# A change to a kernel

A Trainium2 kernel in Tile for eight cores. Each change is traced through the code before it is run; then its result is given, and at the end why.

## The inputs

From the reference program:

~~~python
D_MODEL = 1024
BATCH = 1
SEQ = 2048
DEPTH = 2
CHUNK = 64
Q_BLOCK = 128
CONV_K = 4
EPS = 1e-6
GLA_HEADS = 4
GLA_DK = 64
GLA_DV = 128
GLA_QK = GLA_HEADS * GLA_DK
GLA_WIDTH = GLA_HEADS * GLA_DV
GLA_GATE_RANK = 16
GLA_GATE_TEMP = 16.0
DIFF_HEADS = 4
DIFF_DH = 64
DIFF_DV = 2 * DIFF_DH
DIFF_QK = DIFF_HEADS * 2 * DIFF_DH
DIFF_WIDTH = DIFF_HEADS * DIFF_DV
MIX_WIDTH = GLA_WIDTH + DIFF_WIDTH
GLA_CONV_WIDTH = 2 * GLA_QK + GLA_WIDTH
SPLIT_SIZES = (GLA_QK, GLA_QK, GLA_WIDTH, GLA_GATE_RANK, GLA_WIDTH,
               DIFF_QK, DIFF_QK, DIFF_WIDTH, DIFF_WIDTH)
IN_WIDTH = 2 * GLA_QK + 2 * GLA_WIDTH + GLA_GATE_RANK + 2 * DIFF_QK + 2 * DIFF_WIDTH
kernel_name = "hybrid_gla_diffattn_adaln_trunk"
_drawn_inputs = setup_float32
def setup_float32(seed: int = 0) -> dict:
    key = jax.random.key(0)
    ks = jax.random.split(key, 18)
    f32 = jnp.float32
    L, D = DEPTH, D_MODEL
    n = lambda k, s, sc: (jax.random.normal(k, s, f32) * sc)
    return {
        "x": n(ks[0], (BATCH, SEQ, D), 1.0),
        "c": n(ks[1], (BATCH, D), 1.0),
        "w_ada": n(ks[2], (L, D, 3 * D), 0.5 * D ** -0.5),
        "b_ada": n(ks[3], (L, 3 * D), 0.02),
        "norm_g": 1.0 + n(ks[4], (L, D), 0.02),
        "w_in": n(ks[5], (L, D, IN_WIDTH), D ** -0.5),
        "conv_w": n(ks[6], (L, CONV_K, GLA_CONV_WIDTH), CONV_K ** -0.5),
        "w_gk": n(ks[7], (L, GLA_GATE_RANK, GLA_QK), GLA_GATE_RANK ** -0.5),
        "b_gk": n(ks[8], (L, GLA_QK), 0.1),
        "gla_norm_g": 1.0 + n(ks[9], (L, GLA_DV), 0.02),
        "qn_g": 1.0 + n(ks[10], (L, DIFF_DH), 0.02),
        "kn_g": 1.0 + n(ks[11], (L, DIFF_DH), 0.02),
        "lam_q1": n(ks[12], (L, DIFF_DH), 0.1),
        "lam_k1": n(ks[13], (L, DIFF_DH), 0.1),
        "lam_q2": n(ks[14], (L, DIFF_DH), 0.1),
        "lam_k2": n(ks[15], (L, DIFF_DH), 0.1),
        "diff_norm_g": 1.0 + n(ks[16], (L, DIFF_DV), 0.02),
        "w_out": n(ks[17], (L, MIX_WIDTH, D), MIX_WIDTH ** -0.5),
    }
def setup_float32(seed=0):
    import zlib
    import numpy as np
    out = dict(_drawn_inputs(seed))
    spreads = {}
    factors = {'b_ada': 2.755,
     'norm_g': 8.0,
     'w_gk': 3.956,
     'b_gk': 8.0,
     'gla_norm_g': 8.0,
     'qn_g': 8.0,
     'kn_g': 8.0,
     'lam_q1': 8.0,
     'lam_k1': 8.0,
     'lam_q2': 8.0,
     'lam_k2': 8.0,
     'diff_norm_g': 8.0}
    for name, (base, spread) in spreads.items():
        noise = np.random.default_rng([zlib.crc32(name.encode()), seed]).standard_normal(out[name].shape)
        drawn = base * np.exp(spread * noise) if base else spread * noise
        out[name] = __import__('jax').numpy.asarray(drawn.astype(out[name].dtype))
    for name, factor in factors.items():
        out[name] = (out[name] * factor).astype(out[name].dtype)
    return out
def setup_inputs():
    return {k: jnp.asarray(v).astype(jnp.bfloat16) for k, v in setup_float32(0).items()}
~~~

## The kernel

This version passes the check below. Parts that the changes do not touch are left out, as marked.

~~~python
import math
import numpy as np
import concourse.bass as bass
from concourse import mybir
F32, BF16, F16 = mybir.dt.float32, mybir.dt.bfloat16, mybir.dt.float16
AF = mybir.ActivationFunctionType
# ... lines 7 to 12 stand in the diff
    return {
        "x": (None, eight, None),
        "w_ada": (None, None, eight),
        "b_ada": (None, eight),
    }
def _tables():
    ident = np.eye(128, dtype=np.float32)
    t = np.arange(128)
    same = (t[:, None] // 64) == (t[None, :] // 64)
# ... lines 22 to 26 left out
    per = np.zeros((8, 128, 256 + 8), np.float32)
    for r in range(8):
        s = r % 2
        for half in range(2):
            last = 64 * (2 * s + half + 1)
# ... lines 32 to 34 left out
    ind = np.zeros((128, 128), np.float32)
# ... lines 36 to 39 left out
def kernel(tc, ins, outs):
    nc = tc.nc
    V, A, P, T = nc.vector, nc.scalar, nc.gpsimd, nc.tensor
    common_np, per_np, ind_np = _tables()
    common_d = nc.inline_tensor(common_np, name="common_tab")
    per_d = nc.inline_tensor(per_np, name="percore_tab")
    ind_d = nc.inline_tensor(ind_np, name="ind_tab")
    from contextlib import ExitStack
    with ExitStack() as es:
        pool = lambda n, b, **k: es.enter_context(tc.sbuf_pool(name=n, bufs=b, **k))
        cst = pool("cst", 1)
        wp = pool("wp", 1)
        lay = pool("lay", 1)
        wk = pool("wk", 2)
        sm = pool("sm", 4)
        psS = es.enter_context(tc.psum_pool(name="psS", bufs=2))
# ... lines 56 to 62 stand in the diff
            return ap1d.unsqueeze(0).broadcast_to([128, n])
        T128 = lambda n: slice(n * 128, (n + 1) * 128)
# ... lines 65 to 71 stand in the diff
        nc.sync.dma_start(out=rows[0:8], in_=ins["c"][0].rearrange("(k p) -> k p", p=128))
        nc.scalar.dma_start(out=xb[:, 0], in_=ins["x"][0][0:128, :])
        nc.sync.dma_start(out=rows[8:14], in_=ins["b_ada"].rearrange("l (j p) -> (l j) p", p=128))
        nc.scalar.dma_start(out=xb[:, 1], in_=ins["x"][0][128:256, :])
        nc.sync.dma_start(out=rows[14:30], in_=ins["norm_g"].rearrange("l (k p) -> (l k) p", p=128))
        nc.sync.dma_start(out=common[:], in_=common_d[:, :])
        nc.sync.dma_start(out=wada[0][:], in_=ins["w_ada"][0].rearrange("(k p) c -> p k c", p=128))
# ... lines 79 to 94 stand in the diff
            t = cst.tile([128, 2, w], BF16, name=n + "_b")
            nc.sync.dma_start(out=t[:].rearrange("p l d -> p (l d)"), in_=ins[n][:, :].rearrange("l d -> (l d)").unsqueeze(0).broadcast_to([128, 2 * w]))
            gts[n] = t
# ... lines 98 to 116 stand in the diff
        ident16 = cst.tile([128, 128], F16, name="ident16")
        V.tensor_copy(ident16[:], ident)
        suf16 = cst.tile([128, 130], F16, name="suf16")
        V.tensor_copy(suf16[:], common[:, 128:258])
        negh = cst.tile([128, 16], F32, name="negh")
        V.memset(negh[:], -0.5)
        def psm(dt=F32):
            return psM.tile([128, 512], dt, name="mm", tag="mm")
        def psb():
            return psS.tile([128, 1024], F32, name="S")
# ... lines 127 to 135 left out
        ngT = prm[:, 14:30].rearrange("p (l k) -> p l k", l=2)
# ... lines 137 to 141 left out
        mods = {}
        def do_mod(l):
            ps = psm()
            for j in range(3):
                for k in range(8):
                    T.matmul(ps[:, j:j + 1], lhsT=wada[l][:, k, T128(j)], rhs=cact[:, k:k + 1], start=(k == 0), stop=(k == 7))
            m = cst.tile([128, 3], F32, name=f"modm{l}")
            V.tensor_tensor(m[:], ps[:, 0:3], badaT[:, l, :], op=OP.add)
            every = cst.tile([128, 8, 3], F32, name=f"mode{l}")
# ... lines 151 to 167 stand in the diff
            rs = sm.tile([128, 1], F32, name="rs")
            if halves == 2:
                P.tensor_tensor(ss[:, 0:1], ss[:, 0:1], ss[:, 1:2], op=OP.add)
            rsqrt(rs[:], ss[:, 0:1], 1.0 / 1024, EPS)
            xn = wk.tile([128, 1024], F32, name="xn", tag=f"P{a}")
            V.tensor_scalar(xn[:], src[:, a, :], rs[:], None, op0=OP.mult)
            return xn
        def xn_T(xn):
            ps = psb()
            for k in range(8):
                T.transpose(ps[:, T128(k)], xn[:, T128(k)], ident)
# ... lines 179 to 185 stand in the diff
        def new_hT():
            return lay.tile([128, 2, 8, 128], F16, name="hT", tag="hT")
        maskb = cst.tile([128, 256], BF16, name="maskb")
        ind = cst.tile([128, 128], BF16, name="ind")
        cw = cst.tile([128, 64], F32, name="cw")
        msk = percore[:, 256:264]
        do_mod(0)
        xns = [norm_x(xb, a) for a in range(2)]
        xps = [xn_T(xns[a]) for a in range(2)]
# ... lines 195 to 210 stand in the diff
            mine = lay.tile([128, 8, 640], F16, name="mine", tag="mine")
            qn = lay.tile([128, 2, 512], F16, name="qn", tag="qn")
            kn = lay.tile([128, 2, 512], F16, name="kn", tag="kn")
            mv = mine[:].rearrange("p (h s) f -> p h s f", s=2)
            def proj(ci, a, out):
                for k in range(8):
                    T.matmul(out, lhsT=hT[:, a, k, :], rhs=win[ci][:, k, :], start=(k == 0), stop=(k == 7))
            def qknorm(ci, a, ps):
                sq = wk.tile([128, 512], F32, name="sq", tag="t2k", bufs=3)
# ... lines 220 to 224 left out
                pv = ps.rearrange("p (g d) -> p g d", d=64)
# ... lines 226 to 233 left out
            def qk_T(ci, a):
                src = kn if ci == DK else qn
                ps = psm(F16)
                for h in range(4):
                    T.transpose(ps[:, T128(h)], src[:, a, T128(h)], ident16[:])
                pv = ps[:].rearrange("p (h f) -> p h f", h=4)
                if ci == DK:
                    A.copy(mv[:, :, 0, T128(a)], pv)
                    V.tensor_copy(mv[:, :, 1, T128(a)], pv)
# ... lines 243 to 251 stand in the diff
            def u_proj(c2):
                ps = psm()
                for cc_ in range(2):
                    ct = c2 * 2 + cc_
                    wt = win[GQK] if ct < 4 else win[GV]
                    for k in range(8):
                        T.matmul(ps[:, cc_ * 256:(cc_ + 1) * 256], lhsT=wt[:, k, T128(ct % 4)], rhs=hT[:, :, k, :], start=(k == 0), stop=(k == 7))
                A.copy(uT[:, c2 * 2:c2 * 2 + 2, 3:259], ps[:].rearrange("p (c t) -> p c t", c=2))
            for ci in (DK, DQ):
# ... lines 261 to 264 left out
            v_proj(0)
            qk_T(DK, 0)
            v_proj(1)
            qk_T(DK, 1)
            u_proj(0)
            qk_T(DQ, 0)
            u_proj(1)
            qk_T(DQ, 1)
            E = lay.tile([128, 8, 640], F16, name="E", tag="E")
# ... lines 274 to 280 stand in the diff
            V.tensor_copy(halo_s[:], uT[:, :, 256:259])
            halo = lay.tile([128, 9, 24], F16, name="halo", tag="halo")
            V.memset(halo[:, 0, :], 0.0)
            with tc.collective(replica_groups=GROUPS, shared_outs=[halo[:, 1:9, :]], sems=1, stream="halo") as cc:
# ... lines 285 to 291 stand in the diff
                    P.tensor_tensor(dg[:, j, t * 4:(t + 1) * 4], ident16[:].unsqueeze(1).broadcast_to([128, 4, 128]),
                                    cw[:, l * 32 + j * 8 + t * 4:l * 32 + j * 8 + t * 4 + 4].unsqueeze(2).broadcast_to([128, 4, 128]), op=OP.mult)
            if l == 0:
                for a in range(2):
                    P.tensor_copy(xf[:, a, :], xb[:, a, :])
            lt = sm.tile([128, 2, 64], F32, name="lt", bufs=1)
            for j in range(2):
                P.tensor_tensor(lt[:, j, :], gts[f"lam_q{j + 1}"][:, l, :], gts[f"lam_k{j + 1}"][:, l, :], op=OP.mult)
            ld = sm.tile([128, 2], F32, name="ld")
# ... lines 301 to 303 left out
            nlam = cst.tile([128, 1], F32, name=f"nlam{l}")
            V.tensor_scalar(nlam[:], le[:, 1:2], le[:, 0:1], lam_init, op0=OP.subtract, op1=OP.subtract)
            ogs = lay.tile([128, 2, 128], F32, name="ogs", tag="ogs")
            P.tensor_scalar(ogs[:, 0], gts["gla_norm_g"][:, l, :], 0.5, None, op0=OP.mult)
            P.tensor_scalar(ogs[:, 1], gts["diff_norm_g"][:, l, :], 0.5 * (1.0 - lam_init), None, op0=OP.mult)
            if l == 0:
                V.tensor_copy(maskb[:], percore[:, 0:256])
                V.tensor_copy(ind[:], indf[:])
            def silu2_ps(out, ps_ap, n):
                e = wk.tile([128, 512], F32, name="sile", tag="t2k", bufs=3)
                A.activation(e[:, 0:n], ps_ap, AF.Tanh, scale=0.5)
# ... lines 315 to 320 stand in the diff
            qT = lay.tile([128, 2, 256], F16, name="qT", tag="qT")
            kd = lay.tile([128, 2, 256], F16, name="kd", tag="kd")
            ks = lay.tile([128, 2, 256], F16, name="ks", tag="ks")
            vv = lay.tile([128, 2, 512], F16, name="vv", tag="vv")
            st = lay.tile([128, 2, 4, 128], F32, name="st", tag="st")
# ... lines 326 to 332 stand in the diff
                ps = psm()
                for k in range(8):
                    T.matmul(ps[0:16, 0:256], lhsT=win[GLR][:, k, :], rhs=hT[:, :, k, :], start=(k == 0), stop=(k == 7))
                V.tensor_copy(glrT[0:16, :], ps[0:16, 0:256])
                return glrT
            def gate2(glrT):
                gx = psm()
                for a in range(2):
                    T.matmul(gx[:, a * 256:(a + 1) * 256], lhsT=glrT[:, T128(a)], rhs=gkwA[:, l, :], start=True, stop=True)
                gab = wk.tile([128, 512], F32, name="gab", tag="t2k", bufs=3)
                A.activation(gab[:], gx[:], AF.Abs)
                A.activation(gab[:], gab[:], AF.Exp, scale=-1.0)
                A.activation(gab[:], gab[:], AF.Ln, bias=1.0)
                V.scalar_tensor_tensor(ls[:].rearrange("p a c -> p (a c)"), gx[:], 0.0, gab[:], op0=OP.min, op1=OP.subtract)
            def gate3():
                sfx = psm()
                for a in range(2):
                    T.matmul(sfx[:, a * 256:(a + 1) * 256], lhsT=suf16[:, 0:128], rhs=ls[:, a, :], start=True, stop=True)
                A.activation(dec[:].rearrange("p a c -> p (a c)"), sfx[:], AF.Exp, scale=1.0 / 16)
                bend = psm()
                for pp in range(2):
                    for a in range(2):
                        T.matmul(bend[:, pp * 4 + a * 2:pp * 4 + a * 2 + 2], lhsT=ls[:, a, T128(pp)],
                                 rhs=suf16[:, 128:130], start=True, stop=True)
                A.activation(an[:].rearrange("p a c -> p (a c)"), bend[:, 0:8], AF.Exp, scale=1.0 / 16)
                P.tensor_copy(acum[:, :, 0], an[:, :, 0])
# ... lines 359 to 370 stand in the diff
                    for ct in range(2):
                        for j in range(4):
                            T.matmul(ps[:, a * 256 + ct * 128:a * 256 + (ct + 1) * 128], lhsT=uT[:, 2 + ct, a * 128 + j:a * 128 + j + 128],
                                     rhs=dg[:, j, 2 + ct, :], start=(j == 0), stop=(j == 3))
                silu2_ps(ks[:].rearrange("p a c -> p (a c)"), ps[:], 512)
                V.tensor_tensor(kd[:], ks[:], dec[:], op=OP.mult)
            def conv_v(a):
                ps = psm()
                for ct in range(4):
                    for j in range(4):
                        T.matmul(ps[:, T128(ct)], lhsT=uT[:, 4 + ct, a * 128 + j:a * 128 + j + 128], rhs=dg[:, j, 4 + ct, :],
                                 start=(j == 0), stop=(j == 3))
                silu2_ps(vv[:, a, :], ps[:], 512)
            def states(a):
                for c in range(2):
# ... lines 386 to 393 left out
                    for pp in range(2):
                        u = ps[:, T128(pp)]
                        if n == 0:
                            V.tensor_copy(st[:, pp, 0, :], u)
                        else:
                            V.scalar_tensor_tensor(st[:, pp, n, :], st[:, pp, n - 1, :], an[:, pp, n:n + 1], u, op0=OP.mult, op1=OP.add)
            def state_ag():
                gs = lay.tile([128, 258], F32, name="gs", tag="ks")
                V.tensor_copy(gs[:, 0:256].rearrange("p (a f) -> p a f", a=2), st[:, :, 3, :])
                V.tensor_copy(gs[:, 256:258], acum[:, :, 3])
                gr = lay.tile([128, 8, 258], F32, name="gr", tag="dgr")
# ... lines 405 to 433 stand in the diff
                z = wk.tile([128, 512], F32, name="zs", tag="t2k", bufs=3)
                silu2_ps(z[:], ps[:], 512)
                P.tensor_tensor(G[:, bi, a, :].rearrange("p (h f) -> p h f", h=4), z[:].rearrange("p (h f) -> p h f", h=4),
                                ogs[:, bi, :].unsqueeze(1).broadcast_to([128, 4, 128]), op=OP.mult)
            def gate_bc(hlf):
                ps = psm()
                for j in range(4):
                    tt = 16 + hlf * 4 + j
                    T.matmul(ps[:, T128(j)], lhsT=mf[:, tt:tt + 1].broadcast_to([128, 128]), rhs=ident, start=True, stop=True)
                A.copy(gb[:, hlf * 512:(hlf + 1) * 512], ps[:])
            def gla_out(a, hh):
                ps = psm()
                for pp in range(2):
                    for c in range(2):
                        T.matmul(ps[c * 64:(c + 1) * 64, T128(pp)],
                                 lhsT=qT[hh * 64:(hh + 1) * 64, pp, a * 128 + c * 64:a * 128 + (c + 1) * 64],
                                 rhs=s16[hh * 64:(hh + 1) * 64, pp, a * 2 + c, :], start=True, stop=True)
                sq = wk.tile([128, 512], F32, name="sq", tag="t2k", bufs=3)
                ss = sm.tile([128, 2], F32, name="ss4")
                for pp in range(2):
                    A.activation(sq[:, T128(pp)], ps[:, T128(pp)], AF.Square, accum_out=ss[:, pp:pp + 1])
                rs = sm.tile([128, 2], F32, name="rs4")
                rsqrt(rs[:], ss[:], 1.0 / 128, 4096.0 * EPS)
                for pp in range(2):
                    h = pp * 2 + hh
                    V.scalar_tensor_tensor(mix[:, 0, a, T128(h)], ps[:, T128(pp)], rs[:, pp:pp + 1], G[:, 0, a, T128(h)], op0=OP.mult, op1=OP.mult)
            def mix_T(bi, a):
                pt = psm(F16)
                for h in range(4):
                    T.transpose(pt[:, T128(h)], mix[:, bi, a, T128(h)], ident16[:])
# ... lines 464 to 510 stand in the diff
                nb = (i + 1) * 2
                n4 = min(4, nb - b4)
                pa = psm()
                for j in range(n4):
                    b = b4 + j
                    T.matmul(pa[:, T128(j)], lhsT=d["P"][0][:, T128(b)], rhs=ident16[:], start=True, stop=False)
# ... lines 517 to 523 stand in the diff
                return (i, b4, at)
            def av(g):
                i, b4, at = g
                d = tl_[i]
                nb = (i + 1) * 2
                if b4 == 0:
                    d["po"] = psO.tile([128, 128], F32, name="O")
                po = d["po"][:]
                for j in range(min(4, nb - b4)):
# ... lines 533 to 535 left out
                if b4 + 4 >= nb:
                    ob = wk.tile([128, 128], F32, name="ob")
                    V.tensor_copy(ob[:], po)
                    sq = wk.tile([128, 128], F16, name="sqo", bufs=1)
                    so = sm.tile([128, 1], F32, name="so")
                    A.activation(sq[:], ob[:], AF.Square, accum_out=so[:])
                    ro = sm.tile([128, 1], F32, name="ro")
                    rsqrt(ro[:], so[:], 1.0 / 128, d["el"][:])
                    V.tensor_scalar(osend[:, i, :], ob[:], ro[:], None, op0=OP.mult)
            def f_states():
                states(0)
# ... lines 547 to 603 stand in the diff
                                G[:, 1, a, :].rearrange("p (h f) -> p h f", h=4), op=OP.mult)
            for a in range(2):
                mix_T(1, a)
            if l == 1:
                xo = lay.tile([128, 2, 1024], BF16, name="xo", tag="E")
            xns = []
            for a in range(2):
                outp(a, 4, yps[a])
                for hlf in range(2):
                    hs = slice(hlf * 512, (hlf + 1) * 512)
                    yt = wk.tile([128, 512], F32, name="yt", tag="t2k", bufs=3)
                    V.tensor_tensor(yt[:], yps[a][:, hs], gb[:, hs], op=OP.mult)
                    if l == 0:
                        V.tensor_tensor(xf[:, a, hs], xf[:, a, hs], yt[:], op=OP.add)
                    else:
                        V.tensor_tensor(xo[:, a, hs], xf[:, a, hs], yt[:], op=OP.add)
                        yr = wp.tile([128, 8, 512], BF16, name=f"yr{a}{hlf}", tag=f"win{a * 2 + hlf}")
# ... lines 621 to 627 stand in the diff
            if l == 0:
                mod_g1(1)
                xps = [xn_T(xns[a]) for a in range(2)]
# ... lines 631 to 633 stand in the diff
~~~

## The check

Each version is built for the chip and then run in the instruction-level simulator with its race detector on. The run must end, and the outputs must be finite and agree with the reference within bounds. A version can fail by a data race, a semaphore race, a deadlock, NaN or inf, wrong values, a read of memory that it has not written, or a refusal by the build. The simulator fills memory that was never written with NaN and refuses most reads of bytes that still belong to an earlier tile. Tile gives a tile its slot at its first write; tiles of one tag take their slots in the order in which the code first writes them, while other ready work may be reordered; a deadlock over slots is found when the kernel is built. The race detector takes semaphore waits and drains, with what follows from them, as order. Queue order serves between TensorE's matmuls and transposes, except in the row-tile case below; on another engine it does not order a compute instruction's write after an earlier compute instruction's read, whatever the distance. It also counts as data races, when nothing orders them, two engines on one PSUM bank and 32-partition quadrant, reads included; two matmuls from different row tiles of one tiling mode into one bank and quadrant; and two Pool instructions in which different Q7 cores both read or both write the same 16 partitions, the cores being counted from each operand's start partition. A wait on an engine's compute instruction covers its earlier compute instructions. Most reads of SBUF or PSUM bytes last written under another tensor's name are refused, padding included.

## Change 1, to the kernel above

~~~diff
--- before.py
+++ after.py
@@ -7,6 +7,11 @@
 OP = mybir.AluOpType
 AX = mybir.AxisListType
 EPS = 1e-6
+NSB = 6
+LAG = 3
+PACE = 1.5
+FILL_RATE = 1.1
+TILE_ORDER = [7, 6, 3, 5, 2, 4, 1, 0]
 GROUPS = [list(range(8))]
 def input_shard_spec():
     eight = ("core_a", "core_b", "hbm")
@@ -56,7 +61,7 @@
         psM = es.enter_context(tc.psum_pool(name="psM", bufs=3))
         psO = es.enter_context(tc.psum_pool(name="psO", bufs=1))
         A.preload_act_table_set("exp_and_others")
-        es.enter_context(tc.manual_schedule(engines={mybir.EngineType.PE}))
+        es.enter_context(tc.manual_schedule(engines={mybir.EngineType.PE, mybir.EngineType.SP}))
         pid_sp = nc.sync.partition_id()
         pid_v = nc.vector.partition_id()
         def bcast(ap1d, n):
@@ -65,7 +70,7 @@
         rows = cst.tile([30, 128], BF16, name="rows")
         crow = cst.tile([64, 128], BF16, name="crow")
         xb = lay.tile([128, 2, 1024], BF16, name="xb", tag="mix")
-        wada = [lay.tile([128, 8, 384], BF16, name="wada0", tag="wada"), None]
+        wada = [lay.tile([128, 8, 384], BF16, name="wada0", tag="mine"), None]
         common = cst.tile([128, 258], F32, name="common")
         percore = cst.tile([128, 264], F32, name="percore")
         indf = cst.tile([128, 128], F32, name="indf")
@@ -79,16 +84,20 @@
         nc.sync.dma_start(out=crow[:], in_=ins["conv_w"].rearrange("l j (t p) -> (l j t) p", p=128))
         CH = [(2064, 512), (1552, 512), (2576, 512), (0, 512), (512, 512), (1024, 16), (1040, 512), (3088, 512)]
         DK, DQ, DV, GQK, GV, GLR, GZ, DZ = range(8)
-        def load_win(l, tiles, cis):
+        SYNC = mybir.DependencyInfo(mybir.DependencyClass.Sync, mybir.DependencyReason.DATA)
+        def gated(load, gate):
+            if gate is not None:
+                tc.add_manual_dep(load.ins, gate.ins.name, SYNC, reason="keep the DMA queues short ahead of an exchange")
+        def load_win(l, tiles, cis, gate=None):
             for ci in cis:
                 o, n = CH[ci]
                 t = wp.tile([128, 8, n], BF16, name=f"win{ci}", tag=f"win{ci}")
-                nc.sync.dma_start(out=t[:], in_=ins["w_in"][l].rearrange("(k p) c -> p k c", p=128)[:, :, o:o + n])
+                gated(nc.sync.dma_start(out=t[:], in_=ins["w_in"][l].rearrange("(k p) c -> p k c", p=128)[:, :, o:o + n]), gate)
                 tiles[ci] = t
             return tiles
-        def load_wout(l):
+        def load_wout(l, gate):
             t = wp.tile([128, 8, 1024], BF16, name="wout", tag="wout")
-            nc.sync.dma_start(out=t[:], in_=ins["w_out"][l].rearrange("(k p) c -> p k c", p=128))
+            gated(nc.sync.dma_start(out=t[:], in_=ins["w_out"][l].rearrange("(k p) c -> p k c", p=128)), gate)
             return t
         gts = {}
         def flat_bcast(n, w):
@@ -98,19 +107,6 @@
         win = load_win(0, {}, [DK])
         for n in ("kn_g", "qn_g"):
             flat_bcast(n, 64)
-        load_win(0, win, [DQ, DV])
-        nc.sync.dma_start(out=percore[:], in_=per_d[bass.ds(pid_sp, 1), :, :].rearrange("o p f -> p (o f)"))
-        nc.sync.dma_start(out=indf[:], in_=ind_d[:, :])
-        load_win(0, win, [GQK, GLR])
-        gkwA = cst.tile([17, 2, 256], BF16, name="gkwA")
-        nc.sync.dma_start(out=gkwA[0:16], in_=ins["w_gk"].rearrange("l r c -> r l c"))
-        nc.sync.dma_start(out=gkwA[16:17], in_=ins["b_gk"][:, :].unsqueeze(0))
-        for n in ("lam_q1", "lam_k1", "lam_q2", "lam_k2"):
-            flat_bcast(n, 64)
-        load_win(0, win, [GV])
-        flat_bcast("gla_norm_g", 128)
-        flat_bcast("diff_norm_g", 128)
-        load_win(0, win, [GZ, DZ])
         ident = common[:, 0:128]
         identb = cst.tile([128, 128], BF16, name="identb")
         V.tensor_copy(identb[:], ident)
@@ -151,17 +147,18 @@
             with tc.collective(replica_groups=GROUPS, shared_outs=[every[:]], sems=1, stream="mod") as cc:
                 (recv,) = cc.sems
                 cc.remote_dma_broadcast_einops(every[:], m[:], remote_sem=recv, repeat="R p f -> S p R f")
-                cc.wait_inc(recv, 16, acquire=[every[:]])
+                cc.wait_inc(recv, 16, expected_ns=2500, acquire=[every[:]])
             mods[l] = [every[:].rearrange("p r j -> p (r j)"), None]
         def mod_g1(l):
             mf = mods[l][0]
             g1 = cst.tile([128, 8], F32, name=f"g1_{l}")
-            V.scalar_tensor_tensor(g1[:], mf[:, 8:16], 1.0, ngT[:, l, :], op0=OP.add, op1=OP.mult)
+            gi = V.scalar_tensor_tensor(g1[:], mf[:, 8:16], 1.0, ngT[:, l, :], op0=OP.add, op1=OP.mult)
             mods[l][1] = g1
+            return gi
         xf = lay.tile([128, 2, 1024], F32, name="xf")
         def norm_x(src, a, halves=1):
             ss = sm.tile([128, 2], F32, name="ss")
-            junk = wk.tile([128, 1024], F32, name="junk", tag="nS")
+            junk = wk.tile([128, 1024], F32, name="junk", tag="nS", bufs=NSB)
             w = 1024 // halves
             for h in range(halves):
                 A.activation(junk[:, h * w:(h + 1) * w], src[:, a, h * w:(h + 1) * w], AF.Square, accum_out=ss[:, h:h + 1])
@@ -179,7 +176,7 @@
             return ps
         def hT_evac(hT, a, ps, mf, g1):
             for k in range(8):
-                if k % 8 in (1, 4, 6):
+                if k % 2:
                     A.activation(hT[:, a, k, :], ps[:, T128(k)], AF.Identity, scale=g1[:, k:k + 1], bias=mf[:, k:k + 1])
                 else:
                     V.tensor_scalar(hT[:, a, k, :], ps[:, T128(k)], g1[:, k:k + 1], mf[:, k:k + 1], op0=OP.mult, op1=OP.add)
@@ -195,16 +192,24 @@
         pr2 = psm(BF16)
         T.transpose(pr2[:, 0:64], crow[:], identb[0:64, 0:64])
         V.tensor_copy(cw[:], pr2[:, 0:64])
-        mod_g1(0)
+        gate0 = mod_g1(0)
         hT = new_hT()
         for a in range(2):
             hT_evac(hT, a, xps[a], *mods[0])
+        load_win(0, win, [DQ, DV], gate0)
+        nc.sync.dma_start(out=percore[:], in_=per_d[bass.ds(pid_sp, 1), :, :].rearrange("o p f -> p (o f)"))
+        nc.sync.dma_start(out=indf[:], in_=ind_d[:, :])
+        load_win(0, win, [GQK, GLR])
+        gkwA = cst.tile([17, 2, 256], BF16, name="gkwA")
+        nc.sync.dma_start(out=gkwA[0:16], in_=ins["w_gk"].rearrange("l r c -> r l c"))
+        nc.sync.dma_start(out=gkwA[16:17], in_=ins["b_gk"][:, :].unsqueeze(0))
+        for n in ("lam_q1", "lam_k1", "lam_q2", "lam_k2"):
+            flat_bcast(n, 64)
+        load_win(0, win, [GV])
+        flat_bcast("gla_norm_g", 128)
+        flat_bcast("diff_norm_g", 128)
         for l in range(2):
             mf, g1 = mods[l]
-            if l == 0:
-                wada[1] = lay.tile([128, 8, 384], BF16, name="wada1", tag="wada")
-                nc.sync.dma_start(out=wada[1][:], in_=ins["w_ada"][1].rearrange("(k p) c -> p k c", p=128))
-            wo = load_wout(l)
             lam_init = 0.8 - 0.6 * math.exp(-0.3 * l)
             kg = lay.tile([128, 64], F32, name="kg", tag="kg")
             V.scalar_tensor_tensor(kg[:], gts["qn_g"][:, l, :], 0.125, gts["kn_g"][:, l, :], op0=OP.mult, op1=OP.mult)
@@ -243,9 +248,9 @@
                 else:
                     V.tensor_copy(mv[:, :, a, 256:384], pv)
             def v_proj(a):
-                ps = psm()
-                proj(DV, a, ps[:])
-                pv = ps[:].rearrange("p (h f) -> p h f", h=4)
+                ps = psb()[:, 0:512]
+                proj(DV, a, ps)
+                pv = ps.rearrange("p (h f) -> p h f", h=4)
                 A.copy(mv[:, :, 0, 384 + a * 128:512 + a * 128], pv)
                 V.tensor_copy(mv[:, :, 1, 384 + a * 128:512 + a * 128], pv)
             uT = lay.tile([128, 8, 259], F16, name="uT", tag="uT")
@@ -274,7 +279,7 @@
             with tc.collective(replica_groups=GROUPS, shared_outs=[E[:]], sems=1, stream="qkv") as cc:
                 (recv,) = cc.sems
                 cc.remote_dma_broadcast_einops(E[:], mine[:], remote_sem=recv, rearrange="R p S f -> S p R f")
-                cc.wait_inc(recv, 16, acquire=[E[:]])
+                cc.wait_inc(recv, 16, expected_ns=2500, acquire=[E[:]])
             u_proj(2)
             u_proj(3)
             halo_s = lay.tile([128, 8, 3], F16, name="halo_s", tag="halo_s")
@@ -285,7 +290,7 @@
                 (recv,) = cc.sems
                 cc.remote_dma_broadcast_einops(halo[:, 1:9, :], halo_s[:].rearrange("p c t -> p (c t)"), remote_sem=recv,
                                                repeat="R p f -> S p R f")
-                cc.wait_inc(recv, 16, acquire=[halo[:, 1:9, :]])
+                cc.wait_inc(recv, 16, expected_ns=2500, acquire=[halo[:, 1:9, :]])
             dg = lay.tile([128, 4, 8, 128], BF16, name="dg", tag="dgr")
             for j in range(4):
                 for t in range(2):
@@ -315,6 +320,8 @@
                 V.scalar_tensor_tensor(out, e[:, 0:n], 1.0, ps_ap, op0=OP.add, op1=OP.mult)
             hold = {}
             ls = lay.tile([128, 2, 256], F16, name="ls", tag="ls")
+            aux = lay.tile([128, 2560], F32, name="aux", tag="mine")
+            gb = aux[:, 0:1024]
             dec = lay.tile([128, 2, 256], F16, name="dec", tag="dec")
             an = lay.tile([128, 2, 4], F32, name="an", tag="an")
             acum = lay.tile([128, 2, 4], F32, name="acum", tag="acum")
@@ -326,7 +333,6 @@
             s16 = lay.tile([128, 2, 4, 128], F16, name="s16", tag="s16")
             G = lay.tile([128, 2, 2, 512], F16, name="G", tag="G")
             mix = lay.tile([128, 2, 2, 512], F16, name="mix", tag="mix")
-            gb = lay.tile([128, 1024], F32, name="gb", tag="mine")
             def gate1():
                 glrT = lay.tile([17, 256], F16, name="glrT", tag="glrT")
                 V.memset(glrT[:], 1.0)
@@ -359,12 +365,17 @@
                 for n in range(1, 4):
                     P.tensor_tensor(acum[:, :, n], acum[:, :, n - 1], an[:, :, n], op=OP.mult)
             def conv_q():
-                V.tensor_copy(uT[:, :, 0:3], halo[:, bass.ds(pid_v, 1), :].rearrange("p o (c t) -> p (o c) t", t=3))
+                gate = V.tensor_copy(uT[:, :, 0:3], halo[:, bass.ds(pid_v, 1), :].rearrange("p o (c t) -> p (o c) t", t=3))
                 ps = psm()
                 for ct in range(2):
                     for j in range(4):
                         T.matmul(ps[:, ct * 256:(ct + 1) * 256], lhsT=dg[:, j, ct, :], rhs=uT[:, ct, j:j + 256], start=(j == 0), stop=(j == 3))
                 silu2_ps(qT[:].rearrange("p a c -> p (a c)"), ps[:], 512)
+                if l == 0:
+                    load_win(0, win, [GZ, DZ], gate)
+                    wada[1] = aux[:, 1024:2560].bitcast(BF16).rearrange("p (k c) -> p k c", k=8)
+                    gated(nc.sync.dma_start(out=wada[1], in_=ins["w_ada"][1].rearrange("(k p) c -> p k c", p=128)), gate)
+                hold["wo"] = load_wout(l, gate)
             def conv_k():
                 ps = psm()
                 for a in range(2):
@@ -405,29 +416,37 @@
                 with tc.collective(replica_groups=GROUPS, shared_outs=[gr[:]], sems=1, stream="state") as cc:
                     (recv,) = cc.sems
                     cc.remote_dma_broadcast_einops(gr[:], gs[:], remote_sem=recv, repeat="R p f -> S p R f")
-                    cc.wait_inc(recv, 16, acquire=[gr[:]])
+                    cc.wait_inc(recv, 16, expected_ns=2500, acquire=[gr[:]])
                 return gr
             def prefix(gr):
                 af = lay.tile([128, 8, 2], F32, name="af", tag="af")
-                V.tensor_scalar(af[:], gr[:, :, 256:258], -1.0, None, op0=OP.add)
-                V.tensor_tensor(af[:], af[:], msk.unsqueeze(2).broadcast_to([128, 8, 2]), op=OP.mult)
-                V.tensor_scalar(af[:], af[:], 1.0, None, op0=OP.add)
+                P.tensor_scalar(af[:], gr[:, :, 256:258], -1.0, None, op0=OP.add)
+                P.tensor_tensor(af[:], af[:], msk.unsqueeze(2).broadcast_to([128, 8, 2]), op=OP.mult)
+                P.tensor_scalar(af[:], af[:], 1.0, None, op0=OP.add)
                 wr = lay.tile([128, 8, 2], F32, name="wr", tag="wr")
-                V.memset(wr[:, 6, :], 1.0)
+                P.memset(wr[:, 6, :], 1.0)
                 for r in range(5, -1, -1):
-                    V.tensor_tensor(wr[:, r, :], wr[:, r + 1, :], af[:, r + 1, :], op=OP.mult)
-                V.tensor_tensor(wr[:, 0:7], wr[:, 0:7], msk[:, 0:7].unsqueeze(2).broadcast_to([128, 7, 2]), op=OP.mult)
-                sin = lay.tile([128, 2, 128], F32, name="sin", tag="ls")
-                for pp in range(2):
-                    for r in range(7):
-                        u = gr[:, r, T128(pp)]
-                        if r == 0:
-                            V.tensor_scalar(sin[:, pp, :], u, wr[:, r, pp:pp + 1], None, op0=OP.mult)
-                        else:
-                            V.scalar_tensor_tensor(sin[:, pp, :], u, wr[:, r, pp:pp + 1], sin[:, pp, :], op0=OP.mult, op1=OP.add)
+                    P.tensor_tensor(wr[:, r, :], wr[:, r + 1, :], af[:, r + 1, :], op=OP.mult)
+                P.tensor_tensor(wr[:, 0:7], wr[:, 0:7], msk[:, 0:7].unsqueeze(2).broadcast_to([128, 7, 2]), op=OP.mult)
+                sin = [lay.tile([128, 128], F32, name=f"sin{pp}", tag=f"sin{pp}") for pp in range(2)]
+                for r in range(7):
+                    u = gr[:, r, 0:128]
+                    if r == 0:
+                        gate = P.tensor_scalar(sin[0][:], u, wr[:, r, 0:1], None, op0=OP.mult)
+                    else:
+                        tp = sm.tile([128, 128], F32, name="tp", bufs=2)
+                        P.tensor_scalar(tp[:], u, wr[:, r, 0:1], None, op0=OP.mult)
+                        P.tensor_tensor(sin[0][:], sin[0][:], tp[:], op=OP.add)
+                    u = gr[:, r, 128:256]
+                    if r == 0:
+                        V.tensor_scalar(sin[1][:], u, wr[:, r, 1:2], None, op0=OP.mult)
+                    else:
+                        V.scalar_tensor_tensor(sin[1][:], u, wr[:, r, 1:2], sin[1][:], op0=OP.mult, op1=OP.add)
+                if l == 0:
+                    hold["win"] = load_win(1, {}, [DK, DQ, DV, GQK, GLR, GV], gate)
                 for pp in range(2):
                     for n in range(4):
-                        V.scalar_tensor_tensor(s16[:, pp, n, :], sin[:, pp, :], acum[:, pp, n:n + 1], st[:, pp, n, :], op0=OP.mult, op1=OP.add)
+                        V.scalar_tensor_tensor(s16[:, pp, n, :], sin[pp][:], acum[:, pp, n:n + 1], st[:, pp, n, :], op0=OP.mult, op1=OP.add)
             def gproj(bi, a):
                 ps = psm()
                 proj((GZ, DZ)[bi], a, ps[:])
@@ -464,47 +483,51 @@
                 A.copy(hold["mixT"][:, a, bi * 4:bi * 4 + 4, :], pt[:].rearrange("p (h f) -> p h f", h=4))
             osend = lay.tile([128, 8, 128], F16, name="osend", tag="qn")
             tl_ = {}
-            def s_pair(i, pc):
+            def s_piece(i, pc, m):
                 nk = (i + 1) * 256
                 npc = (nk + 1023) // 1024
-                if pc == 0:
-                    tl_[i] = dict(nS=[wk.tile([128, 2048], F32, name="nS") for _ in range(2)], mx=[sm.tile([128, 2], F32, name="mx") for _ in range(2)])
+                if pc == 0 and m == 0:
+                    tl_[i] = dict(nS=([], []), mx=[sm.tile([128, 2], F32, name="mx", bufs=6) for _ in range(2)], P=[None] * 2, l=[None] * 2)
                 d = tl_[i]
                 w = min(1024, nk - pc * 1024)
-                pss = [psb(), psb()]
-                pbs = [slice(0, 64), slice(64, 128)]
+                ps = psb()
+                pb = slice(m * 64, (m + 1) * 64)
                 for q in range(0, w, 512):
                     sl = (pc * 1024 + q) // 256
                     ww = min(512, w - q)
                     last = pc * 1024 + q + ww == nk
-                    for m in range(2):
-                        T.matmul(pss[m][:, q:q + ww], lhsT=E[pbs[m], i, 256:384], rhs=E[pbs[m], sl:sl + ww // 256, 0:256],
-                                 start=True, stop=not last, skip_group_check=True)
+                    T.matmul(ps[:, q:q + ww], lhsT=E[pb, i, 256:384], rhs=E[pb, sl:sl + ww // 256, 0:256],
+                             start=True, stop=not last, skip_group_check=True)
                     if last:
-                        for m in range(2):
-                            T.matmul(pss[m][:, q + ww - 256:q + ww], lhsT=ind[pbs[m], :], rhs=maskb[pbs[m], :], start=False, stop=True, skip_group_check=True)
-                for m in range(2):
-                    mx = d["mx"][m]
-                    V.tensor_scalar(d["nS"][m][:, pc * 1024:pc * 1024 + w], pss[m][:, 0:w], -1.0, None if pc == 0 else mx[:, pc - 1:pc],
-                                    op0=OP.mult, op1=OP.min, accum_out=mx[:, pc:pc + 1])
+                        T.matmul(ps[:, q + ww - 256:q + ww], lhsT=ind[pb, :], rhs=maskb[pb, :], start=False, stop=True, skip_group_check=True)
+                mx = d["mx"][m]
+                nS = wk.tile([128, 1024], F32, name="nS", bufs=NSB)
+                d["nS"][m].append(nS)
+                V.tensor_scalar(nS[:, 0:w], ps[:, 0:w], -1.0, None if pc == 0 else mx[:, pc - 1:pc],
+                                op0=OP.mult, op1=OP.min, accum_out=mx[:, pc:pc + 1])
                 if pc == npc - 1:
-                    d["P"], d["l"] = [], []
-                    for m in range(2):
-                        pm = wk.tile([128, 2048], F16, name=f"P{m}")
-                        ls_ = sm.tile([128, 1], F32, name=f"ls{m}")
-                        A.activation(pm[:, 0:nk], d["nS"][m][:, 0:nk], AF.Exp, scale=-1.0, bias=d["mx"][m][:, npc - 1:npc], accum_out=ls_[:])
-                        d["P"].append(pm)
-                        d["l"].append(ls_)
-                    cf = sm.tile([128, 1], F32, name="cf")
-                    V.reciprocal(cf[:], d["l"][1][:])
-                    V.scalar_tensor_tensor(cf[:], cf[:], d["l"][0][:], nlam[:], op0=OP.mult, op1=OP.mult)
-                    D = wk.tile([128, 128], BF16, name="D")
-                    V.tensor_scalar(D[:], ident16[:], cf[:], None, op0=OP.mult)
-                    d["D"] = D
-                    el = sm.tile([128, 1], F32, name="el")
-                    P.tensor_tensor(el[:], d["l"][0][:], d["l"][0][:], op=OP.mult)
-                    P.tensor_scalar(el[:], el[:], EPS, None, op0=OP.mult)
-                    d["el"] = el
+                    pm = wk.tile([128, 2048], F16, name=f"P{m}")
+                    lt2 = sm.tile([128, 2], F32, name=f"l{m}", bufs=6)
+                    for c in range(npc):
+                        wc = min(1024, nk - c * 1024)
+                        A.activation(pm[:, c * 1024:c * 1024 + wc], d["nS"][m][c][:, 0:wc], AF.Exp, scale=-1.0, bias=mx[:, npc - 1:npc],
+                                     accum_out=lt2[:, c:c + 1])
+                    if npc == 2:
+                        V.tensor_tensor(lt2[:, 0:1], lt2[:, 0:1], lt2[:, 1:2], op=OP.add)
+                    d["P"][m] = pm
+                    d["l"][m] = lt2[:, 0:1]
+                    if m == 1:
+                        cf = sm.tile([128, 1], F32, name="cf")
+                        V.reciprocal(cf[:], d["l"][1])
+                        V.scalar_tensor_tensor(cf[:], cf[:], d["l"][0], nlam[:], op0=OP.mult, op1=OP.mult)
+                        D = wk.tile([128, 128], BF16, name="D", bufs=3)
+                        V.tensor_scalar(D[:], ident16[:], cf[:], None, op0=OP.mult)
+                        d["D"] = D
+                        el = sm.tile([128, 1], F32, name="el", bufs=6)
+                        P.tensor_tensor(el[:], d["l"][0], d["l"][0], op=OP.mult)
+                        P.tensor_scalar(el[:], el[:], EPS, None, op0=OP.mult)
+                        d["el"] = el
+                return w / 1000
             ng = [0]
             def combine(i, b4):
                 d = tl_[i]
@@ -517,7 +540,7 @@
                     T.matmul(pa[:, T128(j)], lhsT=d["P"][1][:, T128(b)], rhs=d["D"][:], start=False, stop=True)
                 at = wk.tile([128, 512], BF16, name="AT", bufs=3)
                 ng[0] += 1
-                if ng[0] % 4 == 0:
+                if ng[0] % 6 == 0:
                     V.tensor_copy(at[:, 0:n4 * 128], pa[:, 0:n4 * 128])
                 else:
                     A.copy(at[:, 0:n4 * 128], pa[:, 0:n4 * 128])
@@ -547,57 +570,71 @@
                 states(1)
                 hold["gr"] = state_ag()
                 hold["mixT"] = lay.tile([128, 2, 8, 128], F16, name="mixT", tag="uT")
-            fill = [lambda: gate2(hold["glr"]), gate3, conv_q, conv_k, lambda: conv_v(0), lambda: conv_v(1), f_states,
-                    lambda: gproj(0, 0), lambda: gproj(0, 1), lambda: gate_bc(0), lambda: gate_bc(1), lambda: gproj(1, 0)]
+            def outp(a, k0, ps):
+                for k in range(k0, k0 + 4):
+                    for hlf in range(2):
+                        T.matmul(ps[:, hlf * 512:(hlf + 1) * 512], lhsT=hold["mixT"][:, a, k, :], rhs=hold["wo"][:, k, hlf * 512:(hlf + 1) * 512],
+                                 start=(k == 0), stop=(k == 7), skip_group_check=True)
+            fill = [(0.4, gate3), (0.85, conv_q), (0.85, conv_k), (0.85, lambda: conv_v(0)), (0.85, lambda: conv_v(1)), (1.6, f_states),
+                    (1.7, lambda: gproj(0, 0)), (1.7, lambda: gproj(0, 1)), (0.9, lambda: gate_bc(0)), (0.0, lambda: prefix(hold["gr"])), (0.9, lambda: gate_bc(1))]
             if l == 0:
-                fill.append(lambda: do_mod(1))
-            fill += [lambda: prefix(hold["gr"])] + [(lambda a=a, hh=hh: gla_out(a, hh)) for a in range(2) for hh in range(2)]
-            fill += [lambda: mix_T(0, 0), lambda: mix_T(0, 1)]
-            hold["glr"] = gate1()
-            fill.pop(0)()
-            pend, ready = [], []
+                fill.append((0.7, lambda: do_mod(1)))
+            fill += [(1.7, lambda: gproj(1, 0)), (1.7, lambda: gproj(1, 1))]
+            if l == 0:
+                fill.append((0.0, lambda: load_win(1, hold["win"], [GZ, DZ])))
+            fill += [(0.3, lambda a=a, hh=hh: gla_out(a, hh)) for a in range(2) for hh in range(2)]
+            fill += [(0.3, lambda: mix_T(0, 0)), (0.3, lambda: mix_T(0, 1))]
+            gate2(gate1())
+            ready, wait = [], []
             def group():
                 prev = hold.get("prev")
                 g = combine(*ready.pop(0)) if ready else None
                 if prev is not None:
                     av(prev)
                 hold["prev"] = g
-            pairs = [(i, pc) for i in range(7, -1, -1) for pc in range((i + 4) // 4)]
-            for si, (i, pc) in enumerate(pairs):
-                s_pair(i, pc)
-                for _ in range(2):
-                    if ready:
+            def do_fill():
+                c, f = fill.pop(0)
+                f()
+                return c
+            pieces = [(i, pc, m) for i in TILE_ORDER for pc in range((i + 4) // 4) for m in range(2)]
+            tot_fill = sum(c for c, _ in fill)
+            tot_s = sum(1024 if pc < (i + 4) // 4 - 1 else (i + 1) * 256 - pc * 1024 for i, pc, m in pieces) / 1000
+            dfill = ds = budget = 0.0
+            for si, (i, pc, m) in enumerate(pieces):
+                c = s_piece(i, pc, m)
+                ds += c
+                budget += c * PACE
+                while wait and wait[0][0] <= si:
+                    ready += wait.pop(0)[1]
+                while budget > 0:
+                    if fill and (not ready or dfill / tot_fill < ds / tot_s * FILL_RATE):
+                        c = do_fill()
+                        dfill += c
+                    elif ready:
                         group()
-                    if fill:
-                        fill.pop(0)()
-                ready += pend
-                pend = []
-                if (i + 1) * 256 <= (pc + 1) * 1024:
-                    pend = [(i, b4) for b4 in range(0, (i + 1) * 2, 4)]
-            ready += pend
+                        c = 0.85
+                    else:
+                        break
+                    budget -= c
+                budget = min(budget, 1.0)
+                if m == 1 and (i + 1) * 256 <= (pc + 1) * 1024:
+                    wait.append((si + LAG, [(i, b4) for b4 in range(0, (i + 1) * 2, 4)]))
+            fill += [(1.7, lambda a=a: outp(a, 0, yps[a])) for a in range(2)]
+            yps = [psb(), psb()]
+            for _, g in wait:
+                ready += g
             while ready:
                 group()
                 if fill:
-                    fill.pop(0)()
+                    do_fill()
             group()
+            while fill:
+                do_fill()
             orecv = lay.tile([128, 8, 128], F16, name="orecv", tag="kn")
             with tc.collective(replica_groups=GROUPS, shared_outs=[orecv[:]], sems=1, stream="o") as cc:
                 (recv,) = cc.sems
                 cc.remote_dma_broadcast_einops(orecv[:], osend[:], remote_sem=recv, rearrange="R p S f -> S p R f")
-                cc.wait_inc(recv, 16, acquire=[orecv[:]])
-            while fill:
-                fill.pop(0)()
-            gproj(1, 1)
-            if l == 0:
-                win = load_win(1, {}, [DK, DQ, DV, GQK, GLR, GV, GZ, DZ])
-            def outp(a, k0, ps):
-                for k in range(k0, k0 + 4):
-                    for hlf in range(2):
-                        T.matmul(ps[:, hlf * 512:(hlf + 1) * 512], lhsT=hold["mixT"][:, a, k, :], rhs=wo[:, k, hlf * 512:(hlf + 1) * 512],
-                                 start=(k == 0), stop=(k == 7), skip_group_check=True)
-            yps = [psb(), psb()]
-            for a in range(2):
-                outp(a, 0, yps[a])
+                cc.wait_inc(recv, 16, expected_ns=2500, acquire=[orecv[:]])
             ov = orecv[:].rearrange("p (h s) f -> p h s f", s=2)
             for a in range(2):
                 V.tensor_tensor(mix[:, 1, a, :].rearrange("p (h f) -> p h f", h=4), ov[:, :, a, :],
@@ -621,7 +658,7 @@
                         with tc.collective(replica_groups=GROUPS, shared_outs=[yr[:]], sems=1, stream=f"y{a}{hlf}") as cc:
                             (recv,) = cc.sems
                             cc.remote_dma_broadcast_einops(yr[:], xo[:, a, hs], remote_sem=recv, repeat="R p f -> S p R f")
-                            cc.wait_inc(recv, 16, acquire=[yr[:]])
+                            cc.wait_inc(recv, 16, expected_ns=2500, acquire=[yr[:]])
                         nc.sync.dma_start(out=outs[0][0].rearrange("(r a p) d -> p a r d", r=8, a=2)[:, a, :, hs], in_=yr[:])
                 if l == 0:
                     xns.append(norm_x(xf, a, 2))
@@ -631,3 +668,4 @@
                 hT = new_hT()
                 for a in range(2):
                     hT_evac(hT, a, xps[a], *mods[1])
+                win = hold["win"]
~~~

### Trace

**1. Hunks in order.**
- Constants are added, and SP joins PE under `manual_schedule`.
- `wada0` moves from tag `wada` to tag `mine`.
- `load_win` and `load_wout` take a gate. Loads move behind `gate0`, into `conv_q` and into `prefix`.
- `expected_ns` is added to the waits. `junk` gets `bufs=NSB`. The `hT_evac` split changes.
- `v_proj` moves from psM to psS.
- `aux` [128,2560] F32, tag `mine`, holds `gb` (0:1024) and `wada[1]` (1024:2560).
- `prefix` moves half its work to Pool, with `sin0`, `sin1` and `tp`.
- `s_pair` becomes `s_piece`, one map per PSUM tile. `nS` shrinks to 1024 columns with 6 slots.
- `combine` copies on Vector every sixth time. A budget loop paces the work. `outp` half sums become fill. `win` is rebound from `hold["win"]`.

**2. Tag `mine`.** First writes run wada0, mine(0), aux(0), mine(1), aux(1). `wada0` is 6144 B; `mine` is 8·640·2 = 10240 B; `aux` is 2560·4 = 10240 B. The view `aux[:, 1024:2560].bitcast(BF16)` has 3072 elements = 8·384. Does `do_mod(1)` read it unwritten? The load is in `conv_q`, the second fill item; `do_mod(1)` comes after `gate_bc(1)`. `gb` is fully written by two 512-column copies before the `yt` products. In layer 1 nobody reads 1024:2560. The slot passes to mine(1) only after layer 0's `yt` reads, which nothing in layer 1 precedes.

**3. Later loads.** `percore` and `indf` feed `maskb`, `msk` and `ind`, whose first uses lie inside the layer loop, after the loads. `gkwA` rows 0:16 and 16:17 are both loaded before `gate2`. The GZ and DZ tiles enter `win` in `conv_q`, before `gproj(0, 0)`. The `lam_*` and norm gains are loaded before `for l`.

**4. Weights of layer 1.** `hold["win"]` is a fresh dictionary, so the `win` that layer 0's `gproj` reads is untouched. DK, DQ, DV, GQK, GLR and GV are finished on PE before `prefix` (`v_proj`, `u_proj`, `gate1`). GZ and DZ reload only after `gproj(1,1)` in fill order. `win = hold["win"]` runs at the end of layer 0 with all eight keys. `hold["wo"]` is set in `conv_q` of each layer, and both `outp` halves come later.

**5. SP in program order: can a load block what its gate needs?** `gate0` needs the `mod` exchange, whose inputs `wada0`, `rows` and `common` are queued earlier. The `conv_q` gate needs the halo exchange, written earlier in the code. The `prefix` gate needs `gr`, whose exchange precedes it. Layer 1's `load_wout` waits for layer 0's last `outp`, already earlier on PE. No SP entry waits for a later SP entry in the printed lines.

**6. `s_piece` values.** Tile 7 has nk = 2048, two pieces per map. `mx[:, 0:1]` is written at pc 0, read as the second scalar at pc 1, and `mx[:, 1:2]` is the Exp bias, as before the split. Exp runs on chunks c = 0, 1 into `pm` 0:1024 and 1024:2048, with sums in `lt2` columns 0 and 1, then added. With npc = 1 (tiles 3 to 0) column 1 is never read. Tile 4 has nk = 1280; its second chunk is 256 wide and the mask matmul hits columns 0:256 of it, its last 256. All shapes agree.

**7. PSUM.** psS has 2 slots of 2 banks, psM 3 banks, psO 1: 8 banks. Each `s_piece` tile is fed by one row tile (partitions 0–63 or 64–127), so two row tiles do not share a live bank. Reuse follows Vector's read of the previous piece. `v_proj` readers on ScalarE and VectorE share a bank, which Tile serialises. `yps` are first written in `outp`, with separate banks for the two column halves, and no other `psb()` call falls before `outp(a, 4)`.

**8. Deadlock over `P`, `nS` and psS.** `P0`/`P1` have 2 slots, so the Exp of the third tile needs all groups of the first. PE may run 6 (`nS`) + 2 (psS) pieces, counted from the first piece of a blocked tile. By hand for layer 0, fill total 16.5 and score total 18.432:
- si 0–5 do only fill, dfill reaching 9.7.
- Tile 7's groups become ready at si 6 (3 + LAG). One runs at si 6, two at si 7, one at si 8. Tile 3's pieces are si 8–9, so the slots free at once.
- Tile 6's groups run at si 10, 10, 12 and 13; tile 5's pieces are si 10–13.
- Tile 3's groups run at si 15 and 16; tile 2 is si 14–15.
- Tile 5's groups run at si 19, 20 and 21; tile 4 is si 16–19.

The last blocked stretch is tile 4 and tile 1: 4 + 2 = 6 `nS`, with tile 0 in psS. After si 21 tile 4's Exps free four `nS`, tile 0 drains, and `yps` get their slots. In layer 1, without `do_mod`, tile 6's groups finish at si 12. No cycle.

**9. Pool in `prefix`.** Operands are `gr`, `msk`, `wr`, `af`, `sin[0]` and `tp`, all in SBUF from partition 0; the Trainium skill's bar on GpSimd with PSUM is respected. Each core reads its own 16 partitions. `wr[:, 6, :]` is set before r = 5 reads it, and r runs 0–6. `sin[0]` and `sin[1]` are separate tiles.

**10. Space, in bytes per partition at 32-byte padding.**
- wp: 7·8192 + 256 + 16384 = 73984.
- lay: 74336, with `mine` 10240, `E` 10240, `dgr` 8256, `xf` 8192 and `sin` 1024.
- wk: `nS` 24576, `P` 16384, `t2k` 6144, `AT` 3072, `ob` 1024, `D` 768, `sqo` 256 = 52224.
- cst: about 9150. sm: about 3460 visible.

The sum is about 213150. The Trainium skill puts usable SBUF at about 208 KiB (212992) per partition. Growth is 8192 − 6144 + 1024 + 1024 + about 500 = 4608.

**11. Is that a refusal?** The excess is some 160 bytes, smaller than the doubt in the hidden tiles (parameter tiles, `qknorm` statistics) and in the padding of about fifty 4- and 8-byte slots, worth over 1000 bytes. The lines that would settle it are left out and the limit is stated only approximately. The question stays open and is the main risk.

**12. Weighing.** No fault of order, value or slots was found. The riskiest new access is `wada[1]` inside `aux`, closed by the `dma_start(out=wada[1], ...)` in `conv_q` ahead of `do_mod(1)`. A space refusal would be met first, at build. The forecast is a pass, with a space refusal as the live alternative.

Verdict before the run: it passes the check (chance of passing: 62 in 100).

### Result

The version was refused by the build.

~~~text
ValueError: Not enough space for pool "sm" with 3.625 kb per partition, max_allocated=0 in MemoryType.SB. There was 3.03125 kb per partition left
Pool allocated at kernel.py:62
~~~

## Trying a fix

Steps 10 and 11 found the overrun and left it open. Pool `sm` asks for 3.625 kb (3712 bytes) and 3.03125 kb (3104) is left: 608 bytes short. The new tags `sin0` and `sin1` cost 1024; one tile back on tag `ls` frees that and keeps the Pool/Vector split.

~~~diff
--- before.py
+++ after.py
@@ -429,5 +429,6 @@
                     P.tensor_tensor(wr[:, r, :], wr[:, r + 1, :], af[:, r + 1, :], op=OP.mult)
                 P.tensor_tensor(wr[:, 0:7], wr[:, 0:7], msk[:, 0:7].unsqueeze(2).broadcast_to([128, 7, 2]), op=OP.mult)
-                sin = [lay.tile([128, 128], F32, name=f"sin{pp}", tag=f"sin{pp}") for pp in range(2)]
+                sin2 = lay.tile([128, 2, 128], F32, name="sin", tag="ls")
+                sin = [sin2[:, pp, :] for pp in range(2)]
                 for r in range(7):
                     u = gr[:, r, 0:128]
~~~

Tag `ls` already holds 1024 bytes, so `lay` shrinks by 1024 and `sm` should find 4128 bytes for its 3712. The tile waits for the `gate3` matmuls that read `ls`, which precede the state exchange on PE; layer 1's `ls` waits for the `s16` reads. Pool and Vector write disjoint halves. The remaining risk is a race or slot fault that the refusal hid. Chance of passing: 77 in 100.

The patched version passed the check.

The run confirms that 1024 bytes given back in `lay` are enough for `sm`, 416 more than it lacked; the patched version was not run on a chip. It shows no fault behind the refusal. The patch cures the lack of space. It gives up the separate `sin` slots, so the tile waits for the readers of `ls`, as it did before the change. Fewer `nS` slots would also free space, but with less room for `s_piece` to run ahead.

## Why change 1 failed

The padded tags of all SBUF pools open at the same time, each times its buffer count, must fit together in one partition's SBUF (no tile here is placed with `offset=`), and the pool whose allocation comes up short is named even if others grew. The change's net growth is 4608 bytes: `wk` gains 8448 and `sm` 1280, while `lay` shrinks by 5120. Before it, the same pools had 4000 bytes to spare, and the old `sin` took no space of its own.

On a chip. The build refuses this version, so no program exists and nothing reaches a chip.

The trace in hindsight. Step 11 went wrong. Step 10's own total of "about 213150" was already over the 212992 that it used, and its growth of 4608 was right. Step 11 then called the excess "smaller than the doubt in the hidden tiles" and left the question open, and step 12 forecast a pass.

The doubt in the hidden tiles leans one way: a tile in unseen lines may share a counted slot or add bytes, but it takes none away. The padding was no reason to hope either, since step 10 already set out to count "at 32-byte padding", and padding left uncounted would raise the total. Read in that direction, the total leaned to a refusal, though the limit was known only approximately.

Step 10's figure for `sm`, "about 3460 visible", fits the tiles that can be seen; the 3712 of the message shows that tiles in lines left out add about 250 bytes more. A cheap source of the excess was printed too: `tag=f"sin{pp}"` abandoned the slot of `ls`.

To carry over. When a change regroups tiles over tags and buffer counts near the SBUF limit, add up the padded slots in bytes; if the total already exceeds the space, unseen tiles cannot lower it, so forecast a refusal.
